# A change to a kernel

A Trainium2 kernel in raw Bass. Each change is traced through the code before it is run; then its result is given, and at the end why.

## The inputs

From the reference program:

~~~python
D_MODEL = 2048
BATCH = 1
SEQ = 256
DEPTH = 1
HEAD_DIM = 128
N_SB_HEADS = 8
N_DSA_HEADS = 8
N_IDX_HEADS = 16
IDX_DIM = 64
ROPE_THETA = 500000.0
ROPE_DIM = HEAD_DIM // 4
IDX_ROPE_DIM = IDX_DIM // 4
MAX_TOPK = 256
D_FF = 5632
CONV_WIDTH = 3
Q_BLOCK = 128
EPS = 1e-6
SB_W = N_SB_HEADS * HEAD_DIM
DSA_W = N_DSA_HEADS * HEAD_DIM
IDX_QW = N_IDX_HEADS * IDX_DIM
IN_SPLITS = (SB_W, SB_W, SB_W, DSA_W, DSA_W, DSA_W, IDX_QW, IDX_DIM, N_IDX_HEADS, D_MODEL, D_MODEL)
IN_COLS = sum(IN_SPLITS)
IN_OFFSETS = tuple(int(v) for v in np.cumsum(IN_SPLITS)[:-1])
kernel_name = "hybrid_stickbreak_dsa_convffn"
_drawn_inputs = setup_inputs
def setup_inputs(seed: int = 0) -> dict:
    key = jax.random.key(seed)
    ks = jax.random.split(key, 13)
    f32 = jnp.float32
    x = jax.random.normal(ks[0], (BATCH, SEQ, D_MODEL), f32)
    positions = jnp.broadcast_to(jnp.arange(SEQ, dtype=jnp.int32), (BATCH, SEQ))
    attn_norm_g = 1.0 + 0.02 * jax.random.normal(ks[1], (D_MODEL,), f32)
    w_in = jax.random.normal(ks[2], (D_MODEL, IN_COLS), f32) * D_MODEL ** -0.5
    q_norm_g = 1.0 + 0.02 * jax.random.normal(ks[3], (HEAD_DIM,), f32)
    k_norm_g = 1.0 + 0.02 * jax.random.normal(ks[4], (HEAD_DIM,), f32)
    w_branch = jax.random.normal(ks[5], (SB_W + DSA_W, D_MODEL), f32) * SB_W ** -0.5
    w_out = jax.random.normal(ks[6], (D_MODEL, D_MODEL), f32) * D_MODEL ** -0.5
    ffn_norm_g = 1.0 + 0.02 * jax.random.normal(ks[7], (D_MODEL,), f32)
    w_up = jax.random.normal(ks[8], (D_MODEL, 2 * D_FF), f32) * D_MODEL ** -0.5
    conv_w = jax.random.normal(ks[9], (CONV_WIDTH, 2 * D_FF), f32) * CONV_WIDTH ** -0.5
    conv_b = 0.01 * jax.random.normal(ks[10], (2 * D_FF,), f32)
    w_down = jax.random.normal(ks[11], (D_FF, D_MODEL), f32) * D_FF ** -0.5
    return {"x": x, "positions": positions, "attn_norm_g": attn_norm_g, "w_in": w_in,
            "q_norm_g": q_norm_g, "k_norm_g": k_norm_g, "w_branch": w_branch, "w_out": w_out,
            "ffn_norm_g": ffn_norm_g, "w_up": w_up, "conv_w": conv_w, "conv_b": conv_b,
            "w_down": w_down}
def setup_inputs(seed=0):
    import zlib
    import numpy as np
    out = dict(_drawn_inputs(seed))
    spreads = {}
    factors = {'attn_norm_g': 3.152, 'q_norm_g': 8.0, 'k_norm_g': 8.0, 'ffn_norm_g': 3.947, 'conv_b': 8.0}
    for name, (base, spread) in spreads.items():
        noise = np.random.default_rng([zlib.crc32(name.encode()), seed]).standard_normal(out[name].shape)
        drawn = base * np.exp(spread * noise) if base else spread * noise
        out[name] = __import__('jax').numpy.asarray(drawn.astype(out[name].dtype))
    for name, factor in factors.items():
        out[name] = (out[name] * factor).astype(out[name].dtype)
    return out
~~~

## The kernel

This version passes the check below. Parts that the changes do not touch are left out, as marked.

~~~python
import math
from collections import namedtuple
import numpy as np
import concourse.bass as bass
from concourse import mybir
from contextlib import ExitStack
def hybrid_layer(nc, x, positions, attn_norm_g, w_in, q_norm_g, k_norm_g, w_branch, w_out,
                 ffn_norm_g, w_up, conv_w, conv_b, w_down, out):
    f32 = mybir.dt.float32
    f32r = mybir.dt.float32r
    i32 = mybir.dt.int32
    ACT = mybir.ActivationFunctionType
# ... lines 13 to 15 left out
    P = 128
    S, D = x.shape[1], x.shape[2]
    TH = S // P
    KT = D // P
    HD = 128
    NH = 8
    NI, ID = 16, 64
    FF = w_down.shape[0]
    FT = FF // P
# ... lines 25 to 28 left out
    HALF = HD // 4 // 2
    IHALF = ID // 4 // 2
    GRP = 512
    CK = 2
    CPG = KT // CK
    BLOCK = 2 * GRP
    SLOTS = 4
    AHEAD = 3
    NB = 5
    TAIL_AT = 7 * BLOCK
    TAIL = ID + NI
    TAIL_CK = 4
    GATE_AT = TAIL_AT + TAIL
    KEYS = P + S
    C_ROWS = KT // TAIL_CK
# ... lines 44 to 59 left out
    def down_steps():
# ... lines 61 to 68 left out
        second += [(1, rest[11], None)]
        table, chunk = [], C_DOWN
        for i, (m, pair, made) in enumerate(first + second):
            table.append(Step(m, pair, made, chunk, 2 * i))
            chunk += 2 if made is None else 4
# ... lines 74 to 80 stand in the diff
                for q in range(2 * len(STEPS))]
    RAW_BEFORE = [max([o for o in range(q) if RAW_SLOT[o] == RAW_SLOT[q]], default=None)
                  for q in range(2 * len(STEPS))]
    S_LIST = [s for s in STEPS if s.made is not None]
    S_COUNT = {s: i for i, s in enumerate(S_LIST)}
# ... lines 86 to 91 left out
    def summed(m, name):
        return len(ORDER[0]) * m + ORDER[m].index(name) + 1
# ... lines 94 to 102 left out
    with ctx:
        KB = 1024
# ... lines 105 to 107 left out
        def at(name, shape, offset, dtype=f32):
            assert offset + 4 * int(np.prod(shape)) <= ARENA
            return nc.alloc_sbuf_tensor_at(name, [P, *shape], dtype, offset=base + offset)
        def sem(name):
            return ctx.enter_context(nc.semaphore(name))
        hT = at("hT", [KT, 2 * S], 0, f32r)
# ... lines 114 to 122 left out
        raw = [at(f"raw{i}", [2 * GRP], (136 + 4 * i) * KB) for i in range(SLOTS)]
        hi = [at(f"hi{i}", [2 * GRP], (152 + 4 * i) * KB, f32r) for i in range(SLOTS)]
        lo = [at(f"lo{i}", [2 * GRP], (168 + 4 * i) * KB, f32r) for i in range(SLOTS)]
        ident = at("ident", [P], 184 * KB)
        params = at("params", [2 * KT + 4 * 2 * FT], 184 * KB + 512)
# ... lines 128 to 155 left out
        rstd2 = at("rstd2", [TH], Z0 + 96)
# ... lines 157 to 168 left out
        tailT = at("tailT", [S], 125 * KB)
        rows_in = at("rows_in", [6, P], 118 * KB)
        freq = at("freq", [HALF], 121 * KB)
        ang = at("ang", [2, TH, HALF], 121 * KB + 256)
        turn = at("turn", [2, TH, HALF], 121 * KB + 512)
        trig = at("trig", [2, TH, HALF], 121 * KB + 768)
        pos_i = at("pos_i", [TH], 122 * KB, i32)
        pos_f = at("pos_f", [TH], 122 * KB + 64)
# ... lines 177 to 182 stand in the diff
        ms = at("ms", [8], 82 * KB)
        inv = at("inv", [8], 82 * KB + 64)
        rstd = at("rstd", [8], 82 * KB + 128)
        best = at("best", [2, 8], 82 * KB + 192)
        soft = at("soft", [KEYS], 64 * KB)
# ... lines 188 to 193 left out
        junk2 = at("junk2", [TH, GRP], 40 * KB)
# ... lines 195 to 209 left out
        u2_sum = at("u2_sum", [GRP], 196 * KB)
        u3_sum = at("u3_sum", [GRP], 198 * KB)
        def ff_pairs(k, n):
            return ffT[:, 2 * k:2 * (k + n), :].rearrange("p (b k) (q s) -> p b k q s", b=n, q=2)
        banks = [ctx.enter_context(nc.psum_tensor(f"bank{i}", [P, 512], f32)) for i in range(8)]
        A, B = banks[:4], banks[4:]
        DIRECT, PARTIAL = (A, B), (B, A)
        w_landed = [sem(f"w_landed{i}") for i in range(SLOTS + 2)]
# ... lines 218 to 224 stand in the diff
        gain_in = sem("gain_in")
        x_again = sem("x_again")
# ... lines 227 to 232 stand in the diff
        angle_done = sem("angle_done")
        sin_done = sem("sin_done")
        cos_set = sem("cos_set")
        ss_done = sem("ss_done")
        var_done = sem("var_done")
        inv_done = sem("inv_done")
        rstd_done = sem("rstd_done")
        params_T = sem("params_T")
        params_done = sem("params_done")
        xT_full = sem("xT_full")
        xT_hi = sem("xT_hi")
        xT_lo = sem("xT_lo")
        tailT_half = sem("tailT_half")
        tailT_done = sem("tailT_done")
        tail_full = sem("tail_full")
        tok_full = sem("tok_full")
        tok_done = sem("tok_done")
# ... lines 250 to 261 left out
        iqT_full = sem("iqT_full")
        iqT_done = sem("iqT_done")
        sc_full = sem("sc_full")
        relu_done = sem("relu_done")
        score_add = sem("score_add")
        score_masked = sem("score_masked")
        best_done = sem("best_done")
        taken_done = sem("taken_done")
# ... lines 270 to 309 left out
        sb_full = sem("sb_full")
        ds_full = sem("ds_full")
        sb_hi = sem("sb_hi")
        ds_hi = sem("ds_hi")
        sb_done = sem("sb_done")
        ds_done = sem("ds_done")
# ... lines 316 to 356 left out
        def wait_alone(engine, semaphore, value):
            engine.wait_ge(semaphore, value)
            engine.sem_inc(passed, 1)
        def prime(engine, *semaphores):
            for s in semaphores:
                engine.sem_inc(s, 1)
        def wait_full(engine, full, group, count, bank, end):
            if bank < count - 1:
                engine.wait_ge(full, (count - 1) * group + bank + 1)
            else:
                engine.wait_ge(w_used, end)
        @block.sync
        def _(sp):
            def load(slot, dst, src):
                sp.dma_start(dst, src).then_inc(w_landed[slot], 16)
            def load_group(c0, w, step, col, n=CPG, width=GRP, per=CK):
                for j in range(n):
                    wait_alone(sp, lo_done, c0 + j - AHEAD + step)
# ... lines 375 to 388 stand in the diff
                               2 * BLOCK + (NB - 1) * BLOCK + g * GRP - BLOCK * b)
            with sp.Fori(0, 4) as g:
                load_group(C_HEADS, w_in, CPG * g, GRP * g)
            with sp.Fori(0, 8) as g:
                load_group(C_GATES, w_in, CPG * g, GATE_AT + GRP * g)
            with sp.Fori(0, 4) as g:
                load_group(C_BRANCH, w_branch, CPG * g, GRP * g)
            with sp.Fori(0, 4) as g:
                load_group(C_OUT, w_out, CPG * g, GRP * g)
            with sp.Fori(0, NU) as n:
                for b in range(2):
                    load_group(C_UP + b * CPG, w_up, 2 * CPG * n, b * FF + GRP * n)
            for i, step in enumerate(STEPS):
                for k in range(2):
                    q = step.raw + k
                    old = RAW_BEFORE[q]
                    if old is None and q < SLOTS:
                        wait_alone(sp, lo_done, C_DOWN + q - AHEAD)
                    elif old is None:
                        wait_alone(sp, ffT_done, FT)
                    else:
                        was = STEPS[old // 2]
                        wait_alone(sp, lo_done, was.chunk + old % 2 + 1)
                        if was.made is not None:
                            wait_alone(sp, (sum13_done, sum4_done)[old % 2], S_COUNT[was] + 1)
                    kt = 2 * step.pair + k
                    load(RAW_SLOT[q], raw_down[RAW_SLOT[q]][:, :],
                         w_down[kt * P:(kt + 1) * P, step.m * BLOCK:(step.m + 1) * BLOCK])
            for m in range(2):
                for t in range(TH):
                    for h in range(2):
                        cols = slice(m * BLOCK + h * GRP, m * BLOCK + (h + 1) * GRP)
                        name = (("11p2", "12u2"), ("21u3", "22u3")) if m == 0 else \
                            (("11p2", "12v3"), ("21q4", "22e8"))
                        sp.wait_ge(y_summed, summed(m, name[t][h]))
                        sp.dma_start(out[0, t * P:(t + 1) * P, cols], y[:, t, cols])\
                            .then_inc(stored, 16)
            sp.wait_ge(stored, 16 * 4 * TH)
        @block.scalar
        def _(act):
            def split(c0, step=0, slots=1, width=2 * GRP):
                s = c0 % SLOTS
                act.wait_ge(w_landed[s], 16 * (c0 // SLOTS + 1) + 16 * slots * step)
                if c0 >= SLOTS:
                    act.wait_ge(w_used, c0 - SLOTS + 1 + SLOTS * slots * step)
                act.activation(hi[s][:, 0:width], raw[s][:, 0:width], ACT.Copy)\
                    .then_inc(hi_done, 1)
            def norm_rstd(k):
                act.wait_ge(inv_done, k + 1)
                act.activation(rstd2[:, :], inv2[:, :], ACT.Sqrt).then_inc(rstd_done, 1)
            def rms_copy(k):
                act.wait_ge(rms_full, k + 1)
                act.activation(rms_row[:, :], B[0][:, 0:S], ACT.Copy).then_inc(rms_done, 1)
            def transposed_hi(dst, gain, k, kts):
                for kt in kts:
# ... lines 444 to 460 stand in the diff
            act.wait_ge(params_T, 1)
# ... lines 462 to 508 stand in the diff
                                    rows = slice(h * ID, (h + 1) * ID)
                                    act.activation(ikT[rows, h, :], B[0][rows, 0:S], ACT.Copy)\
                                        .then_inc(ikT_hi, 1)
                            continue
                        if g == 0 and j == 5:
                            act.wait_ge(iqT_full, 1 + b)
                            act.activation(iqT[:, :, :].rearrange("p a s -> p (a s)"),
                                           B[0][:, :], ACT.Copy).then_inc(iqT_hi, 1)
                        if g == 1 and j in (1, 5):
# ... lines 518 to 520 left out
                            act.activation(relu[pair][:, :, 0:P],
                                           at0[:, 0:2 * P].rearrange("p (h k) -> p h k", h=2),
                                           ACT.Relu).then_inc(relu_done, 1)
                            act.wait_ge(sc_full, 4 * (b - 1) + 2 * pair + 2)
                            act.activation(relu[pair][:, :, P:KEYS],
                                           at1[:, :].rearrange("p (h k) -> p h k", h=2),
                                           ACT.Relu).then_inc(relu_done, 1)
                    for t in range(TH):
                        wait_full(act, tok_full, 2 * b + g, TH, t,
                                  C_ROWS + CPG * (g + 1) + 2 * CPG * b)
                        act.activation(tok[:, ds(NB - 1 - b, 1), t, g * GRP:(g + 1) * GRP],
                                       A[2 * g + t][:, :].unsqueeze(1), ACT.Copy,
                                       scale=rstd2[:, t:t + 1]).then_inc(tok_done, 1)
# ... lines 534 to 536 left out
            def column_halves(full, done, bank, dst, group, end, tiles=range(4)):
                for ct in tiles:
                    wait_full(act, full, group, 4, ct, end)
                    act.activation(dst[ct][:, :], bank[ct][:, S:2 * S], ACT.Copy).then_inc(done, 1)
            def heads_body(qk, half):
# ... lines 542 to 553 left out
                for r in range(2):
                    act.wait_ge(qn_T, 2 * i + r + 1)
                    act.activation(qkT[:, ds(NH + 2 * i, 2), r * S:(r + 1) * S],
                                   B[r][:, :].rearrange("p (h s) -> p h s", h=2),
                                   ACT.Copy).then_inc(qkT_done, 1)
            act.wait_ge(tok_done, 2 + 4 * NB)
# ... lines 560 to 562 left out
            def gates_body(h):
# ... lines 564 to 589 left out
                for full, done, bank, at_head in ((sb_full, sb_hi, B[2], h),
                                                  (ds_full, ds_hi, B[3], NH + h)):
                    act.wait_ge(full, 1 + h + 1)
                    act.activation(oT[:, ds(at_head, 1), 0:S], bank[:, 0:S].unsqueeze(1),
                                   ACT.Copy).then_inc(done, 1)
            with act.Fori(0, NH) as h:
                gates_body(h)
            def merged_hi(n, ct):
                act.wait_ge(mix_done, 4 * n + ct + 1)
                act.activation(mT[:, ds(4 * n + ct, 1), 0:S], br[0][ct][:, :].unsqueeze(1),
                               ACT.Copy).then_inc(mT_hi, 1)
# ... lines 601 to 656 left out
            def ff_hi(n, ct):
                e = 4 * n + ct
                act.wait_ge(act_done, e + 1)
                act.activation(ffT[:, ds(e, 1), 0:S], conv[1][ct % 2][:, :].unsqueeze(1),
                               ACT.Copy).then_inc(ffT_hi, 1)
# ... lines 662 to 689 left out
            def down_hi(c, src, width=2 * GRP):
                act.wait_ge(w_used, c - SLOTS + 1)
                act.activation(hi[c % SLOTS][:, 0:width], src[:, 0:width], ACT.Copy)\
                    .then_inc(hi_done, 1)
                up_step(NU, c - C_DOWN - AHEAD)
            def weights_in(q):
                act.wait_ge(w_landed[RAW_SLOT[q]], 16 * RAW_TURN[q])
# ... lines 697 to 701 left out
            def left_hi_part(b, pair):
                act.wait_ge(left4_raw, b + 1)
                if pair < 8:
                    act.wait_ge(w_used, STEPS[pair + 1].chunk + 2)
                act.activation(ff_pairs(pair, 2)[:, :, 0, 0, P:S], left_raw[b][:, :, 0, :],
                               ACT.Copy).then_inc(left_hi, 1)
                act.activation(leftb[b][:, :, :, 0, :], left_raw[b][:, :, 1:4, :], ACT.Copy)                    .then_inc(left_hi, 1)
# ... lines 709 to 722 left out
            def copy_p1(m):
                act.wait_ge(w_used, S_LAST[m].chunk + 1)
                if m == 1:
                    act.wait_ge(y_summed, summed(0, "12u2"))
                act.activation(u2_sum[:, :], PARTIAL[m][0][:, :], ACT.Copy).then_inc(p1_copied, 1)
# ... lines 728 to 735 left out
        def _(dve):
            def split(c0, step=0, slots=1, width=2 * GRP):
                s = c0 % SLOTS
                dve.wait_ge(hi_done, c0 + 1 + SLOTS * slots * step)
                dve.tensor_tensor(lo[s][:, 0:width], raw[s][:, 0:width],
                                  hi[s][:, 0:width].bitcast(f32), ALU.subtract)\
                    .then_inc(lo_done, 1)
            def mean_squares(k, parts):
# ... lines 744 to 747 left out
                dve.tensor_scalar(var2[:, :], var2[:, :], 1.0 / D, EPS, ALU.mult, ALU.add)\
# ... lines 749 to 751 left out
            def rms_diagonal(k):
                dve.wait_ge(rstd_done, k + 1)
                for t in range(TH):
                    dve.tensor_scalar(diag[:, t, :], ident[:, :], rstd2[:, t:t + 1], None,
                                      ALU.mult).then_inc(diag_done, 1)
            def transposed_lo(dst, gain, k, kts):
                for kt in kts:
                    dve.wait_ge(xT_hi, k * KT + kt + 1)
                    dve.scalar_tensor_tensor(
# ... lines 761 to 767 stand in the diff
                instruction.then_inc(trig_step, 1)
                dve.wait_ge(trig_step, steps[0])
            def angles():
                dve.wait_ge(pos_in, 16 * TH)
                dve.wait_ge(freq_set, HALF)
                then(dve.tensor_copy(pos_f[:, :], pos_i[:, :]))
                for q in range(2):
                    for t in range(TH):
                        then(dve.tensor_scalar(ang[:, q, t, :], freq[:, :], pos_f[:, t:t + 1], None,
                                               ALU.mult))
                for q in range(2):
                    then(dve.tensor_scalar(turn[:, q, :, :], ang[:, q, :, :], 1.0 / (2 * math.pi),
                                           0.25 * q, ALU.mult, ALU.add))
                then(dve.tensor_scalar(turn[:, :, :, :], turn[:, :, :, :], ROUND, None, ALU.add))
                then(dve.tensor_scalar(turn[:, :, :, :], turn[:, :, :, :], -ROUND, None, ALU.add))
                def flat(t):
                    return t[:, :, :, :].rearrange("p a b c -> p (a b c)")
                for piece in (TWO_PI_A, TWO_PI_B, TWO_PI_C):
                    then(dve.scalar_tensor_tensor(flat(ang), flat(turn), -piece, flat(ang),
                                                  ALU.mult, ALU.add))
                then(dve.tensor_scalar(ang[:, 1, :, :], ang[:, 1, :, :], math.pi / 2, None,
                                       ALU.add))
# ... lines 790 to 806 stand in the diff
                    for e in range(2):
                        dve.tensor_copy(cos_d[:, r, e * HALF:(e + 1) * HALF], trig[:, 1, r % 2, :])\
                            .then_inc(cos_set, 1)
                        dve.tensor_scalar(sin_d[:, r, e * HALF:(e + 1) * HALF],
                                          trig[:, 0, r % 2, :], (-1.0, 1.0)[e], None, ALU.mult)\
                            .then_inc(cos_set, 1)
                for e in range(2):
                    cols = slice(e * IHALF, (e + 1) * IHALF)
                    dve.tensor_copy(cos_i[:, :, cols], trig[:, 1, :, 0:HALF:2])\
                        .then_inc(cos_set, 1)
                    dve.tensor_scalar(sin_i[:, :, cols], trig[:, 0, :, 0:HALF:2],
                                      (-1.0, 1.0)[e], None, ALU.mult).then_inc(cos_set, 1)
            halves = ((0, 0, P), (1, P, KEYS))
            def rows_body(b, index):
# ... lines 821 to 840 stand in the diff
                                dve.tensor_tensor(ikT_lo[rows, h, :], B[0][rows, 0:S],
                                                  ikT[rows, h, :].bitcast(f32), ALU.subtract)\
                                    .then_inc(ikT_done, 1)
                        if index and g == 0 and j == 5:
                            dve.wait_ge(iqT_hi, b)
                            dve.tensor_tensor(iqT_lo[:, :, :].rearrange("p a s -> p (a s)"),
                                              B[0][:, :], iqT[:, :, :].bitcast(f32)
                                              .rearrange("p a s -> p (a s)"),
                                              ALU.subtract).then_inc(iqT_done, 1)
                        if index and g == 1 and j in (2, 6):
                            pair = j // 4
                            for h in range(2):
                                for t, k0, k1 in halves:
                                    k = 2 * pair + h
                                    dve.wait_ge(relu_done, 1 + 4 * (b - 1) + 2 * pair + t + 1)
                                    dve.wait_ge(score_add, 1 + 8 * (b - 1) + 2 * k + t)
                                    dve.scalar_tensor_tensor(
                                        scores[:, k0:k1], relu[pair][:, h, k0:k1],
                                        wix[:, t, ds(4 * (b - 1) + k, 1)], scores[:, k0:k1],
                                        ALU.mult, ALU.add).then_inc(score_add, 1)
# ... lines 861 to 865 left out
            def column_sums(ready, done, bank, halves_, count, dst, tiles=range(4)):
                for ct in tiles:
                    dve.wait_ge(ready, count + ct + 1)
                    dve.tensor_tensor(dst(ct), bank[ct][:, 0:S].unsqueeze(1),
                                      halves_[ct][:, :].unsqueeze(1), ALU.add).then_inc(done, 1)
# ... lines 871 to 875 left out
            def take(i, r):
                for t, k0, k1 in halves:
                    n = 2 * ROUNDS * i + 2 * r + t
                    wait_alone(dve, taken_done, 1 + n)
                    dve.max(best[:, t, :], scores[:, k0:k1]).then_inc(best_done, 1)
                    wait_alone(dve, best_done, n + 1)
                    dve.match_replace(scores[:, k0:k1], best[:, t, :], scores[:, k0:k1], TAKEN)\
                        .then_inc(taken_done, 1)
            def heads_body(qk, half):
                i = 2 * qk + half
                for j in range(CPG):
                    split(C_HEADS + AHEAD + j, i, CPG // SLOTS)
                    if j == 1:
                        dve.wait_ge(sq_done, i + 1)
                        dve.tensor_reduce(ms[:, :], sq[:, :, :, :].rearrange(
                            "p r h d -> p (r h) d"), AX.X, ALU.add).then_inc(ms_done, 1)
# ... lines 892 to 915 left out
            dve.wait_ge(taken_done, 1 + 2 * TOPK // 8)
            dve.tensor_scalar(bias[:, :], scores[:, :], (NONCAUSAL + TAKEN) / 2, MASKED,
                              ALU.is_gt, ALU.mult).then_inc(bias_raw, 1)
            def gates_body(h):
                for j in range(CPG):
# ... lines 921 to 933 left out
                    if j == 2:
                        dve.wait_ge(ln_done, h + 1)
                        dve.scalar_tensor_tensor(stay[:, :], B[0][:, 0:KEYS], 0.0, soft[:, :],
                                                 ALU.max, ALU.add).then_inc(stay_raw, 1)
# ... lines 938 to 973 left out
            def out_body(m, first):
                for g in range(2):
# ... lines 976 to 986 left out
                    for t in range(TH):
                        wait_full(dve, row_full, 2 * m + g, TH, t,
                                  C_OUT + CPG * (g + 1) + 2 * CPG * m)
                        cols = y[:, t, ds(GRP * 2 * m + GRP * g, GRP)]
# ... lines 991 to 1116 left out
            def add_to(m, t, h, term, op=ALU.add):
                cols = quarter(m, t, h)
                dve.tensor_tensor(cols, cols, term, op).then_inc(y_summed, 1)
# ... lines 1120 to 1122 left out
            def add_v5(m):
                dve.wait_ge(w_used, S_LAST[m].chunk + 3)
                add_to(m, 0, 1, PARTIAL[m][1][:, :])
                add_to(m, 1, 1, PARTIAL[m][1][:, :])
            def make_u2_u3(m):
                dve.wait_ge(w_used, S_LAST[m].chunk + 4)
# ... lines 1129 to 1192 left out
        def _(pool):
            pool.memset(ident[:, :], 0.0).then_inc(const_set, 1)
# ... lines 1195 to 1205 left out
            pool.dma_start(rows_in[0:KT, 1, :], ffn_norm_g.rearrange("(t p) -> t p", p=P))\
                .then_inc(conv_in, 16)
            pool.dma_start(rows_in[0:2 * FT, 2:5, :], conv_w.rearrange("k (t p) -> t k p", p=P))\
                .then_inc(conv_in, 16)
            pool.dma_start(rows_in[0:2 * FT, 5, :], conv_b.rearrange("(t p) -> t p", p=P))\
                .then_inc(conv_in, 16)
            pool.dma_start(qk_gain[:, 0, :], q_norm_g.partition_broadcast(P))\
# ... lines 1213 to 1218 stand in the diff
            pool.memset(sb_scale[:, :], SCALE).then_inc(scale_set, 1)
            pool.memset(ikT[:, :, :].bitcast(f32), 0.0).then_inc(ikT_zero, 1)
            pool.memset(ikT_lo[:, :, :].bitcast(f32), 0.0).then_inc(ikT_zero, 1)
            pool.memset(scores[:, :], 0.0).then_inc(score_zero, 1)
            def rotate(dst, src, rot, cos, sin, heads, half, sem_mid, count, sem_end):
                rows = cos.shape[1]
                c = cos[:, :, :].unsqueeze(2).to_broadcast([P, rows, heads, 2 * half])
                s = sin[:, :, :].unsqueeze(2).to_broadcast([P, rows, heads, 2 * half])
                pool.tensor_tensor(rot[:, 0], src(0, 2 * half), c, ALU.mult).then_inc(sem_mid, 1)
                pool.tensor_tensor(rot[:, 1, :, :, 0:half], src(half, 2 * half),
                                   s[:, :, :, 0:half], ALU.mult).then_inc(sem_mid, 1)
                pool.tensor_tensor(rot[:, 1, :, :, half:2 * half], src(0, half),
# ... lines 1231 to 1237 stand in the diff
                    .then_inc(kix_a, 1)
            rotate(k_ix[:, :, :, 0:2 * IHALF],
                   lambda a, b: tail[:, :, a:b].unsqueeze(2).to_broadcast([P, TH, 2, b - a]),
                   rot_k, cos_i, sin_i, 2, IHALF, kix_b, 3, kix_done)
            with pool.Fori(1, NB) as b:
                q4 = tok[:, NB - 1, :, ds(4 * ID * (b - 1), 4 * ID)]\
                    .rearrange("p t (h d) -> p t h d", h=4)
                pool.wait_ge(tok_done, 2 + 4)
                pool.wait_ge(iqT_full, 1 + b - 1)
# ... lines 1247 to 1251 left out
            pool.wait_ge(score_add, 1 + 2 * NI)
# ... lines 1253 to 1288 left out
            def head_body(h, more):
                pool.wait_ge(ds_full, 1 + h)
# ... lines 1291 to 1314 left out
            def mix_body(n, last):
# ... lines 1316 to 1324 left out
                for ct in range(4):
# ... lines 1326 to 1331 left out
                    pool.tensor_tensor(br[0][ct][:, :], br[0][ct][:, :], br[1][ct][:, :],
                                       ALU.add).then_inc(mix_done, 1)
# ... lines 1334 to 1339 left out
            def begin(b, n, ct, ready, at_, done):
# ... lines 1341 to 1343 left out
                pool.wait_ge(ready, at_ + e + 1)
# ... lines 1345 to 1373 left out
        def _(pe):
            def mm(o, l, r, start, stop):
                return pe.matmul(o, l, r, start=start, stop=stop, skip_group_check=True)
            def rows_chunk(c, slot, src, kts, width, outs, first, last, free, full):
                n = len(kts)
                wh = hi[slot][:, 0:n * width].rearrange("p (k c) -> p k c", k=n)
                wl = lo[slot][:, 0:n * width].rearrange("p (k c) -> p k c", k=n)
                pe.wait_ge(lo_done, c)
# ... lines 1382 to 1393 left out
                i.then_inc(w_used, 1)
            def cols_chunk(c, slot, src, kts, bank, first, last, free, full):
                wh = hi[slot][:, :].rearrange("p (k c) -> p k c", k=CK)
                wl = lo[slot][:, :].rearrange("p (k c) -> p k c", k=CK)
                pe.wait_ge(lo_done, c)
# ... lines 1399 to 1411 left out
                i.then_inc(w_used, 1)
            def transposes(k, kts, src):
                for kt in kts:
                    if kt >= 4:
                        pe.wait_ge(xT_lo, k * KT + kt - 3)
                    for t in range(TH):
                        i = pe.transpose(B[kt % 4][:, t * P:(t + 1) * P],
                                         src[:, t, kt * P:(kt + 1) * P], ident[:, :])
                    i.then_inc(xT_full, 1)
            def spread_rms(k):
                pe.wait_ge(scale_set, 1)
                pe.wait_ge(diag_done, TH * (k + 1))
                pe.wait_ge(xT_lo, KT * (k + 1) - 3)
# ... lines 1425 to 1431 stand in the diff
            pe.wait_ge(const_sel, 1)
            keep_warm(11)
# ... lines 1434 to 1464 stand in the diff
                        if index:
                            pe.wait_ge(tok_done, 2 + 4 * (b - 1) + 2 * g + t + 1)
# ... lines 1467 to 1487 stand in the diff
                                    i = pe.transpose(
                                        B[0][:, t * P:(t + 1) * P],
                                        k_ix[:, t, :, :].rearrange("p e d -> p (e d)"),
                                        ident[:, :])
                                i.then_inc(kixT_full, 1)
                            continue
                        if g == 0 and j == 3:
                            pe.wait_ge(iq_done, 3 * b)
                            pe.wait_ge(relu_done, 1 + 4 * (b - 1))
# ... lines 1497 to 1503 left out
                            i.then_inc(iqT_full, 1)
# ... lines 1505 to 1517 left out
            def heads_body(i):
# ... lines 1519 to 1521 left out
                def free0(ct):
                    pe.wait_ge(tok_done, 4 * NB + max(0, ct - 1))
                for j in range(CPG):
# ... lines 1525 to 1527 left out
                    if j == 7:
                        if first_group:
                            pe.wait_ge(relu_done, 1 + NI)
# ... lines 1531 to 1542 left out
            with pe.Fori(0, NH) as h:
                def free_gate(ct):
                    pe.wait_ge(col_done, 16 + 4 * h - 4 + ct + 1)
                for j in range(CPG):
# ... lines 1547 to 1564 left out
                    if j == 4:
                        pe.wait_ge(prob_done, 2 * h + 2)
                        pe.wait_ge(ds_done, 1 + h)
# ... lines 1568 to 1571 left out
                for bank, v, w, full, ready, done in (
# ... lines 1573 to 1579 left out
                        mm(bank[:, P:S], v[:, 1, :], w[:, S:KEYS], False, True).then_inc(full, 1)
            def branch_body(n):
# ... lines 1582 to 1587 left out
                for j in range(CPG):
                    if first_group and j < 4:
                        pe.wait_ge(sb_done, 1 + CK * (j + 1))
# ... lines 1591 to 1646 left out
            def down_product(m, bank, c, half, xh, xl, last=False):
# ... lines 1648 to 1660 left out
                cols = slice(half * GRP, (half + 1) * GRP)
                wh, wl = hi[c % SLOTS][:, cols], lo[c % SLOTS][:, cols]
# ... lines 1663 to 1667 left out
            def down_plain(step, last):
                for k in range(2):
                    c, kt = step.chunk + k, 2 * step.pair + k
# ... lines 1671 to 1680 left out
            def down_summed(step):
                m, c, k, end = step.m, step.chunk, step.pair, step is S_LAST[step.m]
                near, far = DIRECT[m], PARTIAL[m]
                batch, at_ = divmod(step.made, 2)
# ... lines 1685 to 1720 left out
~~~

## The check

Each version is built for the chip and then run in the instruction-level simulator with its race detector on. The run must end, and the outputs must be finite and agree with the reference within bounds. A version can fail by a data race, a semaphore race, a deadlock, NaN or inf, wrong values, a read of memory that it has not written, or a refusal by the build. The simulator fills memory that was never written with NaN and refuses most reads of bytes that still belong to an earlier tile.

## Change 1, to the kernel above

~~~diff
--- before.py
+++ after.py
@@ -74,7 +74,7 @@
         assert all(sorted(s.pair for s in table if s.m == m) == [*range(PAIRS)] for m in range(2))
         return table, chunk
     STEPS, C_END = down_steps()
-    WIDE_FROM = 12
+    WIDE_FROM = 20
     RAW_SLOT = [q % SLOTS if q < WIDE_FROM else (q - WIDE_FROM) % (SLOTS + 2)
                 for q in range(2 * len(STEPS))]
     RAW_TURN = [(C_DOWN // SLOTS if RAW_SLOT[q] < SLOTS else 0) + RAW_SLOT[:q + 1].count(RAW_SLOT[q])
@@ -177,6 +177,9 @@
         k_ix = at("k_ix", [TH, 2, ID], 123 * KB)
         rot_k = at("rot_k", [2, TH, 2, 2 * IHALF], 124 * KB)
         junk = at("junk", [TH, D], 32 * KB)
+        wtail = at("wtail", [KT, TAIL], 73 * KB)
+        wtail_hi = at("wtail_hi", [KT, TAIL], 78 * KB, f32r)
+        wtail_lo = at("wtail_lo", [KT, TAIL], 83 * KB, f32r)
         sq = at("sq", [4, 2, HD], 72 * KB)
         qn = at("qn", [4, 2, HD], 76 * KB)
         rot_d = at("rot_d", [2, 4, 2, 2 * HALF], 80 * KB)
@@ -218,7 +221,7 @@
         hi_done = sem("hi_done")
         lo_done = sem("lo_done")
         w_used = sem("w_used")
-        x_in = [sem(f"x_in{i}") for i in range(C_ROWS * TH)]
+        x_in = [sem(f"x_in{i}") for i in range(4 * TH)]
         pos_in = sem("pos_in")
         small_in = sem("small_in")
         conv_in = sem("conv_in")
@@ -227,6 +230,11 @@
         const_set = sem("const_set")
         const_sel = sem("const_sel")
         scale_set = sem("scale_set")
+        tail_in = sem("tail_in")
+        tail_hi = sem("tail_hi")
+        tail_lo = sem("tail_lo")
+        tail_prod = sem("tail_prod")
+        tail_scaled = sem("tail_scaled")
         freq_set = sem("freq_set")
         warm_set = sem("warm_set")
         trig_step = sem("trig_step")
@@ -375,14 +383,8 @@
                     rows = w[j * per * P:(j + 1) * per * P, ds(col, width)]
                     load(j % SLOTS, raw[j % SLOTS][:, :].rearrange("p (k c) -> p k c", k=per),
                          rows.rearrange("(k p) c -> p k c", p=P))
-            for c in range(C_ROWS):
-                for t in range(TH):
-                    cols = slice(c * GRP, (c + 1) * GRP)
-                    sp.dma_start(y[:, t, cols], x[0, t * P:(t + 1) * P, cols])\
-                        .then_inc(x_in[2 * c + t], 16)
-                rows = w_in[c * TAIL_CK * P:(c + 1) * TAIL_CK * P, TAIL_AT:TAIL_AT + TAIL]
-                load(c, raw[c][:, 0:TAIL_CK * TAIL].rearrange("p (k c) -> p k c", k=TAIL_CK),
-                     rows.rearrange("(k p) c -> p k c", p=P))
+            for s in range(SLOTS):
+                sp.sem_inc(w_landed[s], 16)
             with sp.Fori(0, NB) as b:
                 for g in range(2):
                     load_group(C_ROWS + g * CPG, w_in, 2 * CPG * b,
@@ -444,17 +446,19 @@
                     act.wait_ge(xT_full, k * KT + kt + 1)
                     act.activation(dst[:, kt, 0:S], B[kt % 4][:, 0:S], ACT.Copy,
                                    scale=params[:, gain + kt:gain + kt + 1]).then_inc(xT_hi, 1)
-            prime(act, relu_done)
+            prime(act, relu_done, tok_done, tok_done, *[hi_done] * C_ROWS)
             act.dma_start(rows_in[0:KT, 0, :], attn_norm_g.rearrange("(t p) -> t p", p=P))\
                 .then_inc(small_in, 16)
-            for t in range(TH):
-                act.dma_start(pos_i[:, t:t + 1], positions[0, t * P:(t + 1) * P].unsqueeze(1))\
-                    .then_inc(pos_in, 16)
+            for q in range(4):
+                for t in range(TH):
+                    cols = slice(q * GRP, (q + 1) * GRP)
+                    act.dma_start(y[:, t, cols], x[0, t * P:(t + 1) * P, cols])\
+                        .then_inc(x_in[2 * q + t], 16)
             act.wait_ge(warm_set, 1)
             act.activation(warm[:, :], warm[:, :], ACT.Sqrt).then_inc(passed, 1)
             def squares(half, t):
-                for c in range(2 * half, 2 * half + 2):
-                    act.wait_ge(x_in[2 * c + t], 16)
+                for q in (2 * half, 2 * half + 1):
+                    act.wait_ge(x_in[2 * q + t], 16)
                 act.activation(junk[:, t, half * BLOCK:(half + 1) * BLOCK],
                                y[:, t, half * BLOCK:(half + 1) * BLOCK], ACT.Square,
                                accum_out=ss[:, t, half:half + 1]).then_inc(ss_done, 1)
@@ -462,47 +466,54 @@
             act.activation(params[:, 0:KT], A[3][:, 0:KT], ACT.Copy)\
                 .then_inc(params_done, 1)
             act.wait_ge(params_done, 1)
-            for c in range(C_ROWS):
-                if c > 1:
-                    split(c, width=TAIL_CK * TAIL)
-                transposed_hi(hT, 0, 0, range(TAIL_CK * c, TAIL_CK * (c + 1)))
-                if c <= 1:
-                    split(c, width=TAIL_CK * TAIL)
-                if c == 1:
-                    squares(0, 0)
+            transposed_hi(hT, 0, 0, range(0, 2))
             split(C_ROWS)
-            squares(0, 1)
+            transposed_hi(hT, 0, 0, range(2, 4))
             split(C_ROWS + 1)
-            squares(1, 0)
             split(C_ROWS + 2)
-            squares(1, 1)
-            act.wait_ge(params_T, 2)
-            act.activation(params[:, KT:2 * KT + 8 * FT], A[3][:, KT:2 * KT + 8 * FT],
-                           ACT.Copy).then_inc(params_done, 1)
-            act.wait_ge(w_used, C_ROWS)
-            act.activation(tailT[0:TAIL, :], A[2][0:TAIL, S:2 * S], ACT.Copy)\
-                .then_inc(tailT_half, 1)
+            transposed_hi(hT, 0, 0, range(4, 6))
+            def tail_split(h):
+                act.wait_ge(tail_in, 16 * 4)
+                kts = slice(h * KT // 2, (h + 1) * KT // 2)
+                act.activation(wtail_hi[:, kts, :], wtail[:, kts, :], ACT.Copy)\
+                    .then_inc(tail_hi, 1)
             def rows_body(b, index):
                 for g in range(2):
                     for j in range(CPG):
                         split(C_ROWS + AHEAD + g * CPG + j, b, 2 * CPG // SLOTS)
                         if not index:
-                            if (g, j) == (0, 1):
+                            if g == 0 and j < 5:
+                                transposed_hi(hT, 0, 0, range(2 * j + 6, 2 * j + 8))
+                            if g == 0 and 1 <= j < 5:
+                                squares((j - 1) // 2, (j - 1) % 2)
+                            if (g, j) == (0, 5):
+                                act.wait_ge(params_T, 2)
+                                act.activation(params[:, KT:2 * KT + 8 * FT],
+                                               A[3][:, KT:2 * KT + 8 * FT],
+                                               ACT.Copy).then_inc(params_done, 1)
+                            if (g, j) == (0, 6):
+                                tail_split(0)
                                 norm_rstd(0)
-                            if (g, j) == (0, 3):
+                            if (g, j) == (0, 7):
+                                tail_split(1)
+                                act.wait_ge(rstd_done, 1)
+                            if (g, j) == (1, 0):
+                                rms_copy(0)
+                            if (g, j) == (1, 1):
+                                act.wait_ge(angle_done, 1)
+                                act.activation(trig[:, :, :, :], ang[:, :, :, :], ACT.Sin)\
+                                    .then_inc(sin_done, 1)
+                                act.wait_ge(tail_prod, 1)
+                                act.activation(tailT[0:TAIL, :], B[2][0:TAIL, S:2 * S], ACT.Copy)\
+                                    .then_inc(tailT_half, 1)
+                            if (g, j) == (1, 2):
                                 act.wait_ge(tail_full, 1)
-                                act.wait_ge(rstd_done, 1)
                                 for t in range(TH):
                                     act.activation(tail[:, t, :],
                                                    B[1][:, t * TAIL:(t + 1) * TAIL], ACT.Copy,
-                                                   scale=rstd2[:, t:t + 1]).then_inc(tok_done, 1)
-                            if (g, j) == (0, 5):
-                                rms_copy(0)
-                            if (g, j) == (0, 6):
-                                act.wait_ge(angle_done, 1)
-                                act.activation(trig[:, :, :, :], ang[:, :, :, :], ACT.Sin)\
-                                    .then_inc(sin_done, 1)
-                            if (g, j) == (1, 4):
+                                                   scale=rstd2[:, t:t + 1])\
+                                        .then_inc(tail_scaled, 1)
+                            if (g, j) == (1, 7):
                                 act.wait_ge(kixT_full, 1)
                                 act.wait_ge(ikT_zero, 2)
                                 for h in range(2):
@@ -761,7 +772,7 @@
                         dst[:, kt, S:2 * S], B[kt % 4][:, 0:S],
                         params[:, gain + kt:gain + kt + 1], dst[:, kt, 0:S].bitcast(f32),
                         ALU.mult, ALU.subtract).then_inc(xT_lo, 1)
-            prime(dve, score_add, taken_done, sb_done, ds_done)
+            prime(dve, score_add, taken_done, sb_done, ds_done, *[lo_done] * C_ROWS)
             steps = [0]
             def then(instruction):
                 steps[0] += 1
@@ -790,17 +801,18 @@
                 dve.tensor_scalar(flat(ang), flat(ang), SIN_MAX, -SIN_MAX, ALU.min, ALU.max)\
                     .then_inc(angle_done, 1)
             dve.wait_ge(params_done, 1)
-            for c in range(C_ROWS):
-                if c > 1:
-                    split(c, width=TAIL_CK * TAIL)
-                transposed_lo(hT, 0, 0, range(TAIL_CK * c, TAIL_CK * (c + 1)))
-                if c <= 1:
-                    split(c, width=TAIL_CK * TAIL)
-            for c in range(C_ROWS, C_ROWS + AHEAD):
-                split(c)
-            dve.wait_ge(tailT_half, 1)
-            dve.tensor_tensor(tailT[0:TAIL, :], A[2][0:TAIL, 0:S], tailT[0:TAIL, :], ALU.add)\
-                .then_inc(tailT_done, 1)
+            transposed_lo(hT, 0, 0, range(0, 2))
+            split(C_ROWS)
+            transposed_lo(hT, 0, 0, range(2, 4))
+            split(C_ROWS + 1)
+            split(C_ROWS + 2)
+            transposed_lo(hT, 0, 0, range(4, 6))
+            def tail_split(h):
+                dve.wait_ge(tail_hi, h + 1)
+                kts = slice(h * KT // 2, (h + 1) * KT // 2)
+                dve.tensor_tensor(wtail_lo[:, kts, :], wtail[:, kts, :],
+                                  wtail_hi[:, kts, :].bitcast(f32), ALU.subtract)\
+                    .then_inc(tail_lo, 1)
             def tables():
                 dve.wait_ge(sin_done, 1)
                 for r in range(4):
@@ -821,20 +833,29 @@
                 for g in range(2):
                     for j in range(CPG):
                         split(C_ROWS + AHEAD + g * CPG + j, b, 2 * CPG // SLOTS)
-                        if not index and (g, j) == (0, 0):
+                        if not index and g == 0 and j < 5:
+                            transposed_lo(hT, 0, 0, range(2 * j + 6, 2 * j + 8))
+                        if not index and (g, j) == (0, 5):
                             dve.wait_ge(const_sel, 2)
                             mean_squares(0, 2)
-                        if not index and (g, j) == (0, 2):
+                        if not index and (g, j) == (0, 6):
+                            tail_split(0)
+                        if not index and (g, j) == (0, 7):
+                            tail_split(1)
                             rms_diagonal(0)
-                        if not index and (g, j) == (0, 3):
+                        if not index and (g, j) == (1, 0):
                             angles()
-                        if not index and (g, j) == (0, 6):
+                        if not index and (g, j) == (1, 1):
+                            dve.wait_ge(tailT_half, 1)
+                            dve.tensor_tensor(tailT[0:TAIL, :], B[2][0:TAIL, 0:S], tailT[0:TAIL, :],
+                                              ALU.add).then_inc(tailT_done, 1)
+                        if not index and (g, j) == (1, 2):
                             tables()
-                        if not index and (g, j) == (0, 4):
-                            dve.wait_ge(tok_done, TH)
+                        if not index and (g, j) == (1, 3):
+                            dve.wait_ge(tail_scaled, TH)
                             dve.tensor_scalar(wix[:, :, :], tail[:, :, ID:TAIL], IDX_SCALE, None,
                                               ALU.mult).then_inc(wix_done, 1)
-                        if not index and (g, j) == (1, 4):
+                        if not index and (g, j) == (1, 7):
                             dve.wait_ge(ikT_hi, 2)
                             for h in range(2):
                                 rows = slice(h * ID, (h + 1) * ID)
@@ -1213,6 +1234,13 @@
                 .then_inc(gain_in, 16)
             pool.dma_start(qk_gain[:, 1, :], k_norm_g.partition_broadcast(P))\
                 .then_inc(gain_in, 16)
+            for t in range(TH):
+                pool.dma_start(pos_i[:, t:t + 1], positions[0, t * P:(t + 1) * P].unsqueeze(1))\
+                    .then_inc(pos_in, 16)
+            for c in range(4):
+                rows = w_in[c * 4 * P:(c + 1) * 4 * P, TAIL_AT:TAIL_AT + TAIL]
+                pool.dma_start(wtail[:, 4 * c:4 * c + 4, :],
+                               rows.rearrange("(k p) c -> p k c", p=P)).then_inc(tail_in, 16)
             for i, f in enumerate(FREQS):
                 pool.memset(freq[:, i:i + 1], f).then_inc(freq_set, 1)
             pool.memset(one[:, :], 1.0).then_inc(scale_set, 1)
@@ -1231,7 +1259,7 @@
                                    s[:, :, :, half:2 * half], ALU.mult).then_inc(sem_mid, 1)
                 pool.wait_ge(sem_mid, count)
                 pool.tensor_tensor(dst, rot[:, 0], rot[:, 1], ALU.add).then_inc(sem_end, 1)
-            pool.wait_ge(tok_done, TH)
+            pool.wait_ge(tail_scaled, TH)
             pool.wait_ge(cos_set, 20)
             for e in range(2):
                 pool.tensor_copy(k_ix[:, :, e, 2 * IHALF:ID], tail[:, :, 2 * IHALF:ID])\
@@ -1425,7 +1453,7 @@
                 for t in range(TH):
                     i = mm(B[0][:, t * P:(t + 1) * P], one[:, :], diag[:, t, :], True, True)
                 i.then_inc(rms_full, 1)
-            prime(pe, iqT_full, sb_full, ds_full)
+            prime(pe, iqT_full, sb_full, ds_full, *[w_used] * C_ROWS)
             def keep_warm(count):
                 for _ in range(count):
                     pe.transpose(A[0][:, 0:P], ident[:, :], ident[:, :])
@@ -1434,31 +1462,27 @@
             pe.wait_ge(small_in, 16)
             pe.transpose(A[3][:, 0:KT], rows_in[0:KT, 0, :], ident[0:KT, 0:KT])\
                 .then_inc(params_T, 1)
-            for t in range(TH):
-                pe.wait_ge(x_in[t], 16)
-            transposes(0, range(TAIL_CK), y)
-            for c in range(C_ROWS):
-                if c + 1 < C_ROWS:
-                    for t in range(TH):
-                        pe.wait_ge(x_in[2 * (c + 1) + t], 16)
-                    transposes(0, range(TAIL_CK * (c + 1), TAIL_CK * (c + 2)), y)
-                pe.wait_ge(xT_lo, TAIL_CK * (c + 1))
-                wh = hi[c][:, 0:TAIL_CK * TAIL].rearrange("p (k c) -> p k c", k=TAIL_CK)
-                wl = lo[c][:, 0:TAIL_CK * TAIL].rearrange("p (k c) -> p k c", k=TAIL_CK)
-                pe.wait_ge(lo_done, c + 1)
-                for j in range(TAIL_CK):
-                    kt = TAIL_CK * c + j
-                    mm(A[2][0:TAIL, :], wh[:, j, :], hT[:, kt, :], kt == 0, False)
-                    i = mm(A[2][0:TAIL, 0:S], wl[:, j, :], hT[:, kt, 0:S], False, kt == KT - 1)
-                i.then_inc(w_used, 1)
-            pe.wait_ge(conv_in, 16 * 3)
-            pe.wait_ge(params_done, 1)
-            pe.transpose(A[3][:, KT:2 * KT], rows_in[0:KT, 1, :], ident[0:KT, 0:KT])
-            for k in range(4):
-                at_ = 2 * KT + 2 * FT * k
-                i = pe.transpose(A[3][:, at_:at_ + 2 * FT], rows_in[0:2 * FT, 2 + k, :],
-                                 ident[0:2 * FT, 0:2 * FT])
-            i.then_inc(params_T, 1)
+            def x_transposes(kts):
+                for t in range(TH):
+                    pe.wait_ge(x_in[2 * (kts[0] // 4) + t], 16)
+                transposes(0, kts, y)
+            x_transposes(range(0, 4))
+            def tail_product():
+                pe.wait_ge(tail_lo, 2)
+                for kt in range(KT):
+                    mm(B[2][0:TAIL, :], wtail_hi[:, kt, :], hT[:, kt, :], kt == 0, False)
+                    i = mm(B[2][0:TAIL, 0:S], wtail_lo[:, kt, :], hT[:, kt, 0:S], False,
+                           kt == KT - 1)
+                i.then_inc(tail_prod, 1)
+            def other_params():
+                pe.wait_ge(conv_in, 16 * 3)
+                pe.wait_ge(params_done, 1)
+                pe.transpose(A[3][:, KT:2 * KT], rows_in[0:KT, 1, :], ident[0:KT, 0:KT])
+                for k in range(4):
+                    at_ = 2 * KT + 2 * FT * k
+                    i = pe.transpose(A[3][:, at_:at_ + 2 * FT], rows_in[0:2 * FT, 2 + k, :],
+                                     ident[0:2 * FT, 0:2 * FT])
+                i.then_inc(params_T, 1)
             def rows_body(b, index):
                 for g in range(2):
                     def free(t):
@@ -1467,21 +1491,28 @@
                         elif g == 1:
                             pe.wait_ge(params_done, 2)
                     for j in range(CPG):
+                        if not index and g == 0:
+                            pe.wait_ge(xT_lo, CK * (j + 1))
                         rows_chunk(C_ROWS + g * CPG + j + 1 + 2 * CPG * b, j % SLOTS, hT,
                                    range(CK * j, CK * (j + 1)), GRP,
                                    [(A[2 * g + t], t, 0, GRP) for t in range(TH)], j == 0,
                                    j == CPG - 1, free, tok_full)
                         if not index:
-                            if (g, j) == (0, 2):
+                            if g == 0 and j < 6:
+                                x_transposes(range(2 * j + 4, 2 * j + 6))
+                            if (g, j) == (0, 4):
+                                other_params()
+                            if (g, j) == (0, 7):
+                                spread_rms(0)
+                                tail_product()
+                            if (g, j) == (1, 1):
                                 pe.wait_ge(tailT_done, 1)
                                 for t in range(TH):
                                     i = pe.transpose(B[1][:, t * TAIL:(t + 1) * TAIL],
                                                      tailT[0:TAIL, t * P:(t + 1) * P],
                                                      ident[0:TAIL, 0:TAIL])
                                 i.then_inc(tail_full, 1)
-                            if (g, j) == (0, 4):
-                                spread_rms(0)
-                            if (g, j) == (1, 3):
+                            if (g, j) == (1, 6):
                                 pe.wait_ge(kix_a, 2)
                                 pe.wait_ge(kix_done, 1)
                                 for t in range(TH):
~~~

### Trace

1. Inventory, in diff order.
 - `WIDE_FROM` 12→20: changes `RAW_SLOT`, `RAW_TURN`, `RAW_BEFORE`.
 - New SBUF `wtail`, `wtail_hi`, `wtail_lo` at 73, 78, 83 KB.
 - `x_in` is sized by `4 * TH`; five new `tail_*` semaphores.
 - SP drops the x and tail loads and adds 16 to `w_landed[0..3]`.
 - ACT primes `tok_done` by 2 and `hi_done` by 4, loads x, and spreads `transposed_hi`, squares and tail work over the first `rows_body`.
 - DVE primes `lo_done` by 4 and moves matching work.
 - Pool loads positions and `wtail`, and waits on `tail_scaled`.
 - PE primes `w_used` by 4, interleaves transposes with row chunks, and builds the tail product in `B[2]` instead of `A[2]`.

2. Do the primed counters agree with the old numbering? `C_ROWS = KT // TAIL_CK` = 16/4 = 4. Chunk 4 in slot 0 waits `w_landed[0]` ≥ 16·2 = 32: 16 from `sp.sem_inc` and 16 from its load. Chunk 8 waits 48. Its load waits `lo_done` ≥ 4+4−3 = 5, so chunk 4 has been split first. ACT's chunk 4 wants `w_used` ≥ 1, primed; chunk 8 wants 5, which only PE's chunk 4 gives. DVE's chunk 4 wants `hi_done` ≥ 5, and PE wants `lo_done` ≥ 5; both exceed the prime. Each prime is on the engine that later increments. Mixing an SP increment with DMA increments on `w_landed` goes against the Trainium skill's DMA page, which says a DMA semaphore must be 0 at first use. Every wait here needs the full sum, so no wait can be met early; what remains is whether a checker enforces that rule, which no printed line shows.

3. Tail scaling used to raise `tok_done` by 2; now two primes do. Consumers of tail, the DVE `wix` step and Pool's key copies, both wait `tail_scaled` ≥ TH. Later `tok_done` values such as `2 + 4 * (b - 1)` keep their offset.

4. Do x and the transposes stay ordered? `x_in[2q+t]` has one DMA each. PE's `x_transposes` waits index `2 * (kts[0] // 4) + t`: kts 4,5 → 2,3; kts 14,15 → 6,7. Bank reuse: kt 4 waits `xT_lo` ≥ 1, kt 15 waits 12. DVE's `xT_lo` follows `xT_hi`, so both readers have finished. Each g=0 chunk waits `xT_lo` ≥ 2(j+1), covering its `hT` tiles.

5. Can the interleaving deadlock? First trip: ACT does kt 0,1, split 4, kt 2,3, splits 5,6, then waits `xT_full` ≥ 5 and 6. PE gives those after chunk 4, which needs `xT_lo` 2 and `lo_done` 5; DVE provides both before it reaches kt 4. Middle: ACT at (0,4) splits chunk 11, needing `w_used` 8 (PE j=3), then kt 14,15, transposed after PE j=5, whose chunk 9 was split at (0,2). ACT at (0,5) splits chunk 12 with `w_used` 9 (j=4), then waits `params_T` 2 from `other_params` right after j=4. Last of g=0: PE j=7 needs `lo_done` 12 (split at (0,4)) and `xT_lo` 16; no loop of waits appears.

6. Tail chain. ACT (0,6) and (0,7) wait `tail_in` ≥ 64, the sum of all four DMAs, so no partial count passes. DVE waits `tail_hi` h+1; PE waits `tail_lo` 2. DVE's diagonal at (0,7) waits `rstd_done`, from ACT (0,6), which follows DVE's (0,5) mean. ACT (1,0) `rms_copy` waits PE's spread after (0,7). ACT (1,1) needs `w_used` 13 for chunk 16, from PE's chunk 12 whose `free` wants `params_done` 2 from (0,5). Then angles, sine, `tail_prod`, `tailT_half`; PE (1,1) waits `tailT_done`; ACT (1,2) needs `w_used` 14, given before PE blocks. Pool needs `cos_set` 20, from DVE (1,2); PE (1,6) waits Pool; ACT (1,7) needs chunk 18, PE's j=6 chunk, issued before that wait. It drains.

7. PSUM. `B[2]` last held kt 14; PE's j=7 wait `xT_lo` ≥ 16 puts its readers before the tail product. ACT reads columns S:2S after `tail_prod`, DVE columns 0:S after `tailT_half`, so the two do not overlap. The 16 start/accumulate pairs are the only group in that bank. `B[1]` is written after `tailT_done`. `B[0]`: rms written after `xT_lo` 13, read at (1,0); key transposes wait `kix_done`, which rests on `cos_set`, `sin_done` and so on ACT after `rms_copy`. `A[3]` keeps `params_done` 2.

8. Does moving `ikT` from (1,4) to (1,7) expose `B[0]` to the next writer, the iq transposes at b=1, (0,3)? That chunk is 4+16+3 = 23 and waits `lo_done` 24. DVE's split 23 is the first of b=1, after its `ikT_lo` pair at (1,7), which waits `ikT_hi` 2. The skill describes VectorE as strict FIFO, and the completion of split 23 comes behind those reads. It holds.

9. SBUF: each new array is 16·80·4 = 5120 B, 5 KB, so 73–88 KB. Printed neighbours there, `sq`, `qn`, `rot_d`, `ms`, `best`, belong to heads work; `sq` spans 72–76 KB. PE's tail reads finish before `tail_prod`, long before the heads phase. `soft` at 64 KB is a heads/gates buffer of 1.5 KB and stops short. Several allocation lines are left out, `tok`, `ikT`, `scores`, `relu` among them; whether one sits in 73–88 KB is not visible. `wtail` is written by four DMAs covering kt 0–15 entirely.

10. `WIDE_FROM` = 20: q 0–19 use q%4; q 20–23 use slots 0–3 with predecessors 16–19; q 24, 25 take slots 4, 5 first and wait `ffT_done` ≥ FT. SP's loads stay in order. `RAW_BEFORE` and `RAW_TURN` are recomputed from the list: q 20 has turn base + 6 in slot 0. Could four slots for steps 6 to 9 stall a summed step? Load q then waits for q−4, two steps back, as steps 2 to 7 did before. The ACT and DVE order in that phase is left out, so read-ahead beyond two steps cannot be tested.

11. Operand legality: the tail matmul keeps 80 stationary columns, f32r on both sides and 512 output columns; Pool touches only SBUF and DMA; no cast.

12. Weighing. No printed line yields a race or a cycle. The riskiest new access is the tail product into `B[2]`, closed by `pe.wait_ge(xT_lo, CK * (j + 1))` at j=7 with `tail_lo` 2. Residual risks are hidden buffers under 73–88 KB and a down-phase stall. The forecast is that the version passes.

Verdict before the run: it passes the check (chance of passing: 75 in 100).

### Result

The version passed the check. It also gave the right result on a Trainium2 chip.

## Why change 1 passed

A near version failed with a data race:

~~~text
RaceCondition: Single-core race (core 0)
READ(rstd2_104) without proper synchronization with prior op WRITE(rstd2_104) which is Activation instruction #44, but this READ is only synchronized with Activation instructions through #40.
Prior Instruction I-1286 : ACT Activation wait:S[inv_done]>=1 out=[dt.float32@rstd2_104_set:[[2, 128], [1, 2]]] in=[dt.float32@inv2_102_set:[[2, 128], [1, 2]], 0, 1, 0] func=ActivationFunctionType.Sqrt  update:S[rstd_done]++1
[cut]
~~~

From that version to this one:

~~~diff
--- before.py
+++ after.py
@@ -497,4 +497,5 @@
                             if (g, j) == (0, 7):
                                 tail_split(1)
+                                act.wait_ge(rstd_done, 1)
                             if (g, j) == (1, 0):
                                 rms_copy(0)
@@ -508,5 +509,4 @@
                             if (g, j) == (1, 2):
                                 act.wait_ge(tail_full, 1)
-                                act.wait_ge(rstd_done, 1)
                                 for t in range(TH):
                                     act.activation(tail[:, t, :],
~~~

The tightest place is `rstd2`. ACT writes it in `norm_rstd(0)` at (0, 6). After the j loop of g = 0, ACT reads it as `scale=rstd2[:, t:t + 1]` in the `tok` copies. Both instructions are on ACT, and `wait_full`, on `tok_full` for t = 0 and on `w_used` for t = 1, does not wait for the Sqrt. The line that orders them is `act.wait_ge(rstd_done, 1)` at (0, 7), ahead of those copies.

In the near version that wait stood at (1, 2), before the `tail` scaling but after the first `tok` copies. Its message reports a read of `rstd2` against the Sqrt (Activation #44), synchronized only through #40. The message does not name the reader. By elimination it is a `tok` copy of g = 0: `rms_diagonal` has its own `rstd_done` wait, the `tail` scaling came after the wait at (1, 2), and no other printed ACT line between the two places of that wait reads `rstd2`.

The original kernel had the wait at (0, 3), also before those copies.

The rule comes from the message: on ACT, a write needs a wait or an explicit drain before the same engine's read of it. The Trainium skill's VectorE page agrees, having measured stale same-engine reads, a ScalarE accumulator output used as the next `scale` among them. It also reports that one intervening DVE op removed the effect. Two ACT activations stand between here; no chip run of the near version is shown.

The trace in hindsight. Steps 5 to 7 decided it: recounted, their waits order the new interleaving and drain it. The main gap is in step 6, which follows `rstd_done` to "DVE's diagonal" but never to ACT's own `tok` copies after (0, 7), so the tightest risk stayed unexamined; step 12 named `B[2]` as riskiest instead.

Steps 9 and 10 rested on left-out lines. The pass settles them for this run: no hidden buffer clashes at 73 to 88 KB, and no stall with four slots through q 19. Step 2's doubt about `sp.sem_inc` on `w_landed` is settled too: the checker accepts it, and the chip run gave the right result.

To carry over. When a change moves work between loop positions in raw Bass, check for each moved wait every later read of the guarded buffer, including reads on the engine that wrote it and operands such as `scale`.
